# A change to a kernel

A Trainium2 kernel in Tile. Each change is traced through the code before it is run; then its result is given, and at the end why.

## The inputs

From the reference program:

~~~python
D_MODEL = 1024
BATCH = 1
SEQ = 2048
DEPTH = 1
HEAD_DIM = 64
ATT_WIDTH = D_MODEL // 2
N_ATT_HEADS = ATT_WIDTH // HEAD_DIM
DIL_PATTERNS = ((128, 1), (512, 4), (2048, 16))
POOL_WIDTH = D_MODEL - ATT_WIDTH
POOL_WINDOWS = (2, 4, 8, 16)
N_POOL_GROUPS = len(POOL_WINDOWS)
POOL_GROUP_DIM = POOL_WIDTH // N_POOL_GROUPS
IN_WIDTH = 3 * ATT_WIDTH + POOL_WIDTH
MIX_WIDTH = ATT_WIDTH + POOL_WIDTH
D_FF = ((8 * D_MODEL // 3 + 127) // 128) * 128
CONV_WIDTH = 3
PLE_DIM = 256
EPS = 1e-6
kernel_name = "hybrid_dilated_attn_multiscale_pool_block"
_drawn_inputs = setup_inputs
def setup_inputs(seed: int = 0) -> dict:
    key = jax.random.key(seed)
    ks = jax.random.split(key, 20)
    f32 = jnp.float32
    def nrm(k, shape, scale):
        return jax.random.normal(k, shape, f32) * scale
    return {
        "x": nrm(ks[0], (BATCH, SEQ, D_MODEL), 1.0),
        "p": nrm(ks[1], (DEPTH, BATCH, SEQ, PLE_DIM), 1.0),
        "ln_mix": 1.0 + nrm(ks[2], (DEPTH, D_MODEL), 0.02),
        "w_in": nrm(ks[3], (DEPTH, D_MODEL, IN_WIDTH), D_MODEL ** -0.5),
        "pool_w": nrm(ks[4], (DEPTH, N_POOL_GROUPS, POOL_GROUP_DIM, POOL_GROUP_DIM), POOL_GROUP_DIM ** -0.5),
        "pool_scale": 1.0 + nrm(ks[5], (DEPTH, POOL_WIDTH), 0.1),
        "w_out": nrm(ks[6], (DEPTH, MIX_WIDTH, D_MODEL), MIX_WIDTH ** -0.5),
        "ln_ffn": 1.0 + nrm(ks[7], (DEPTH, D_MODEL), 0.02),
        "w_up": nrm(ks[8], (DEPTH, D_MODEL, 2 * D_FF), D_MODEL ** -0.5),
        "conv_w": nrm(ks[9], (DEPTH, CONV_WIDTH, 2 * D_FF), CONV_WIDTH ** -0.5),
        "conv_b": nrm(ks[10], (DEPTH, 2 * D_FF), 0.02),
        "w_down": nrm(ks[11], (DEPTH, D_FF, D_MODEL), D_FF ** -0.5),
        "ln_ple": 1.0 + nrm(ks[12], (DEPTH, D_MODEL), 0.02),
        "w_ple_gate": nrm(ks[13], (DEPTH, D_MODEL, D_MODEL), D_MODEL ** -0.5),
        "w_ple": nrm(ks[14], (DEPTH, PLE_DIM, D_MODEL), PLE_DIM ** -0.5),
        "ln_final": 1.0 + nrm(ks[15], (D_MODEL,), 0.02),
    }
def setup_inputs(seed=0):
    import zlib
    import numpy as np
    out = dict(_drawn_inputs(seed))
    spreads = {}
    factors = {'ln_mix': 4.524, 'ln_ffn': 4.694, 'conv_b': 4.798, 'ln_ple': 8.0, 'ln_final': 2.861}
    for name, (base, spread) in spreads.items():
        noise = np.random.default_rng([zlib.crc32(name.encode()), seed]).standard_normal(out[name].shape)
        drawn = base * np.exp(spread * noise) if base else spread * noise
        out[name] = __import__('jax').numpy.asarray(drawn.astype(out[name].dtype))
    for name, factor in factors.items():
        out[name] = (out[name] * factor).astype(out[name].dtype)
    return out
~~~

## The kernel

This version passes the check below. Parts that the changes do not touch are left out, as marked.

~~~python
import itertools
import math
from contextlib import ExitStack
import concourse.bass as bass
import concourse.tile as tile
from concourse import mybir
from concourse.masks import make_identity
from concourse._compat import with_exitstack
F32 = mybir.dt.float32
F32R = mybir.dt.float32r
AF = mybir.ActivationFunctionType
ALU = mybir.AluOpType
PSUM = bass.MemoryType.PSUM
DRAM = bass.MemoryType.DRAM
P = 128
D = 1024
KD = D // P
S = 2048
H = 8
DH = 64
NPAIR = H // 2
FF = 2816
NF = FF // P
CH = 512
NCH = S // CH
NQ = S // P
PLE = 256
KP = PLE // P
EPS = 1e-6
BIG = 3.0e38
QSCALE = -(DH ** -0.5)
WINDOWS = (2, 4, 8, 16)
V_MIX, V_FFN, V_PLE, V_FIN = 0, 8, 16, 24
V_PS = 32
# ... lines 35 to 41 stand in the diff
    return ap.bitcast(F32)
def rdma(nc, dst, src):
    nc.sync.dma_start(fp(dst) if dst.dtype == F32R else dst, fp(src) if src.dtype == F32R else src)
class Ticker:
    def __init__(self):
        self.todo = []
    def later(self, n, fn):
        self.todo.append([n, fn])
    def tick(self):
        due = []
        for e in self.todo:
# ... lines 53 to 55 left out
        for e in due:
            self.todo.remove(e)
# ... lines 58 to 61 left out
def split(nc, hi, lo, src, low=None):
    nc.scalar.copy(hi, src)
    (low or nc.gpsimd).tensor_tensor(lo, src, fp(hi), op=ALU.subtract)
def mm3(nc, ps, wh, wl, ah, al, first, last, again=False):
    nc.tensor.matmul(ps, wh, ah, start=first, stop=False, skip_group_check=again)
    nc.tensor.matmul(ps, wh, al, start=False, stop=False, skip_group_check=again)
    nc.tensor.matmul(ps, wl, ah, start=False, stop=last, skip_group_check=again)
def rms_scale(nc, g, st, acc, n=CH):
# ... lines 70 to 77 left out
def inv_root(nc, g, st, nj):
    ms = g.tiny.tile([P, 4], F32, tag="ms", bufs=2, name="ms")
    nc.scalar.activation(ms[:, :nj], st[:, :nj], AF.Identity, bias=g.eps, scale=1.0 / D)
    pw = g.tiny.tile([P, 4], F32, tag="pw", bufs=8, name="pw")
    nc.gpsimd.tensor_tensor(pw[:, :nj], ms[:, :nj], g.mhalf[:, :nj], op=ALU.pow)
    return pw
def spread_prep(nc, g, pool, pw, n=CH):
    nj = n // P
    ph = g.tiny.tile([P, 4], F32R, tag="ph", bufs=2, name="ph")
    pl = g.tiny.tile([P, 4], F32, tag="pl", bufs=2, name="pl")
    nc.vector.tensor_copy(ph[:, :nj], pw[:, :nj])
    nc.vector.tensor_tensor(pl[:, :nj], pw[:, :nj], fp(ph[:, :nj]), op=ALU.subtract)
    dgs = []
    for part in (fp(ph), pl):
        dg = g.f32r_tile(pool).rearrange("p (a b) -> p a b", a=4)
        nc.vector.tensor_tensor(
            dg[:, :nj],
            g.ident[:, None, :].to_broadcast([P, nj, P]),
            part[:, :nj, None].to_broadcast([P, nj, P]),
            op=ALU.mult,
        )
        dgs.append(dg)
    return dgs
def spread(nc, pool, g, bc, dgs, n=CH):
    nj = n // P
    for i, dg in enumerate(dgs):
# ... lines 104 to 120 left out
def normed(nc, g, hi, lo, src, inv, col, eng=None):
    gain = g.vec[:, col : col + 1]
    (eng or nc.vector).tensor_tensor(src, src, inv, op=ALU.mult)
    nc.scalar.activation(hi, src, AF.Copy, scale=gain)
    nc.vector.scalar_tensor_tensor(lo, src, gain, fp(hi), op0=ALU.mult, op1=ALU.subtract)
ACFG = dict(nk=3, sc=5, ml=[[1,3,5,11],[1,3,5,7]], pq=[], ph=[1,2,4,8], fi=1, mn=[1,2],ld=4, lu=2, la=3, a0=1, low=[[[1, 0], [1, 1], [1, 1], [0, 0]], [[0, 0]] * 4, [[0, 0]] * 4], man=("PE", "ACT", "DVE", "POOL"))
EN = dict(PE=mybir.EngineType.PE, ACT=mybir.EngineType.Activation, DVE=mybir.EngineType.DVE, POOL=mybir.EngineType.Pool)
def phase_project(tc, g, xT, w_in, pool_w, rcnt):
    nc = tc.nc
    tk = g.ticker
    NZ, NV = 6, 3
    chunks = [(0, 256), (256, 256)] + [(t, CH) for t in range(CH, S, CH)]
    with ExitStack() as ctx:
        wres = ctx.enter_context(tc.tile_pool(name="a_w", bufs=1, reuse_waits="tile"))
        sb = ctx.enter_context(tc.tile_pool(name="a_sb", bufs=1, reuse_waits="tile"))
        psum = ctx.enter_context(tc.tile_pool(name="a_ps", bufs=6, space=PSUM, reuse_waits="tile"))
        psum1 = ctx.enter_context(tc.tile_pool(name="a_ps1", bufs=1, space=PSUM, reuse_waits="tile"))
        def small(name):
            return sb.tile([P, CH], F32, tag="raw", bufs=3, name=name)
# ... lines 140 to 147 left out
        def fetch(c, grp, k):
            i = (grp * KD + k) % 3 if c == 0 and grp < 3 else 0
            tag, bufs = (("raw", 3), ("wuh", 3), ("wul", 3))[i]
            raw = sb.tile([P, 512], F32R if i else F32, tag=tag, bufs=bufs, name=f"wr{grp}_{k}")
            raw = fp(raw) if i else raw
            nc.sync.dma_start(raw, w_in[k * P : (k + 1) * P, grp * 512 : (grp + 1) * 512])
            return raw
        def load_w(pool, raw, grp, k, tag, bufs, low=None):
# ... lines 156 to 163 left out
        held = {}
# ... lines 165 to 183 left out
            st.pw = rms_scale(nc, g, psum1.tile([P, CH], F32, tag="st", name="st"), st.acc, st.n)
            st.dgs = spread_prep(nc, g, sb, st.pw, st.n)
        def spread_(st):
            st.inv = spread(nc, None, g, psum1.tile([P, CH], F32, tag="st", name="bc"), st.dgs, st.n)[:, : st.n]
# ... lines 188 to 230 left out
        for c, (t0, n) in enumerate(chunks):
# ... lines 232 to 234 left out
            for gi, grp in enumerate((0, 1, 2, 3) if not final else (0, 1, 3, 2)):
# ... lines 236 to 241 left out
                for k in range(KD if not apart else 0):
# ... lines 243 to 280 left out
                    if c == 0 and gi == 0 and k == 4:
                        raw = small("pw_raw")
# ... lines 283 to 291 left out
                for j in range(nt):
                    if apart:
                        for k in range(KD):
                            js = slice(j * P, (j + 1) * P)
                            ah, al = cur.hn[k]
# ... lines 297 to 339 left out
def pool_branch(nc, g, sb, psum, c, q, ps, t0, n, tail, rc, pw_h, pw_l, zpair, final):
    HALO = 15
    w = WINDOWS[q]
    cs = slice(t0, t0 + n)
# ... lines 344 to 351 left out
    def means():
        cur, first, have, i = u, 0, 1, 0
        while have < w:
            nxt = sb.tile([P, HALO + CH], F32, tag=("sa", "sb")[i % 2], name="ws")
            first += have
            eng = nc.gpsimd if q in ACFG["pq"] and n == CH and have in ACFG["ph"] else nc.vector
# ... lines 358 to 378 left out
    def finish(dh, dlo):
        py = psum.tile([P, CH], F32, tag="py", name="py")[:, :n]
        mm3(nc, py, pw_h[:, q, :], pw_l[:, q, :], dh, dlo, True, True)
        sc = g.vec[:, V_PS + q : V_PS + q + 1]
        hi, lo = zpair("m", n)
        def emit():
            nc.scalar.activation(hi, py, AF.Copy, scale=sc)
            nc.vector.scalar_tensor_tensor(lo, py, sc, fp(hi), op0=ALU.mult, op1=ALU.subtract)
            nc.gpsimd.dma_start(fp(g.mh[4 + q][:, cs]), fp(hi))
            nc.gpsimd.dma_start(fp(g.ml[4 + q][:, cs]), fp(lo))
        g.ticker.later(1, emit)
    g.ticker.later(ACFG["ml"][1 if final else 0][q], means)
def tokens(t, n):
    return t[:, n // 4, :, 32 * (n % 4) : 32 * (n % 4) + 32]
def two_tiles(t, n):
    c, m = divmod(n, 4)
    if m:
        return t[:, c, :, 32 * m - 32 : 32 * m + 32].rearrange("p r (b j) -> p b r j", b=2)
# ... lines 397 to 411 stand in the diff
            pr, e = h // 2, h % 2
            rows = slice(DH * e, DH * e + DH)
            t.qhh = sb.tile([P, S], F32R, tag=f"qhh{e}", bufs=1, name=f"qhh{h}")
            t.qll = sb.tile([P, S], F32R, tag=f"qll{e}", bufs=1, name=f"qll{h}")
            t.qr = t.qhh.rearrange("p (c r) -> p r c", r=4)
            t.qlr = t.qll.rearrange("p (c r) -> p r c", r=4)
            t.ks = sb.tile([P, NCH, 4, P], F32R, tag=f"ks{e}", bufs=1, name=f"ks{h}")
            t.nb = sb.tile([P, 256], F32, tag=f"nb{e}", bufs=1, name=f"nb{h}")
            t.fb = sb.tile([P, 512], F32, tag=f"fb{e}", bufs=1, name=f"fb{h}")
            both = lambda z: z[pr][None, rows].to_broadcast([2, DH, S])
            return [
                (t.qhh, both(g.qh)),
                (t.ks.rearrange("p c r j -> p (c r j)"), g.kk[pr][:, rows].rearrange("a p c r j -> a p (c r j)")),
                (t.qll, both(g.ql)),
                (t.fb, far_b[h]),
                (t.nb, near_b[h]),
            ]
        near_v = g.vn.rearrange("n r j (p h) a d -> (r j) n p (h a d)", h=2)
# ... lines 430 to 440 stand in the diff
                pt = pairs[h // 2] = Shared()
                pt.st1 = mx.tile([P, 2, 2, NQ], F32, tag="st1", bufs=2, name="st1")
                pt.st3 = mx.tile([P, 4, 2, 2, 4], F32, tag="st3", bufs=2, name="st3")
                pt.s1 = mx.tile([P, S], F32, tag="s1", bufs=2, name="s1")
                pt.s3 = mx.tile([P, 4, CH], F32, tag="s3", bufs=2, name="s3")
            st = steps[s] = Shared()
            st.n = n = n - n % 4 + CFG["perm"][n % 4]
            st.t, st.pt, st.e = heads[h], pairs[h // 2], h % 2
            st.r, st.i = divmod(n, 4)
            st.nb, st.nf = min(n, 1) + 1, st.i + 1
            st.wn, st.wf = st.nb * P, st.nf * P
# ... lines 452 to 459 stand in the diff
            st.fv = ps_f.tile([P, CH], F32, tag="f", name="sf")[:, : st.wf]
            keys = t.ks[:, : st.nf, st.r, :]
            cl = slice(st.i * P, (st.i + 1) * P)
            nc.tensor.matmul(st.fv, t.qr[:, st.r, cl], keys, start=True, stop=False)
            nc.tensor.matmul(st.fv, t.qlr[:, st.r, cl], keys, start=False, stop=True)
        def near_scores(s):
# ... lines 466 to 470 left out
            keys = tokens(t.ks, n) if st.nb == 1 else two_tiles(t.ks, n)
            qs = slice(n * P, (n + 1) * P)
            nc.tensor.matmul(st.nv, t.qhh[:, qs], keys, start=True, stop=False, skip_group_check=True)
            nc.tensor.matmul(st.nv, t.qll[:, qs], keys, start=False, stop=True, skip_group_check=True)
        def near_max(s):
            st = steps[s]
            nc.vector.tensor_tensor_reduce(
                st.tt[:, st.ns], st.nv, st.t.nb[:, 256 - st.wn :], 1.0, BIG, ALU.add, ALU.min, st.nm1
            )
        def far_max(s):
            st = steps[s]
            nc.vector.tensor_tensor_reduce(
                st.tt[:, st.fs], st.fv, st.t.fb[:, 512 - st.wf :], 1.0, BIG, ALU.add, ALU.min, st.nm3
            )
        def near_exp(s):
            st = steps[s]
            nc.scalar.activation(st.ee[:, st.ns], st.tt[:, st.ns], AF.Exp, bias=st.nm1, scale=-1.0, accum_out=st.d1)
        def far_exp(s):
            st = steps[s]
# ... lines 490 to 496 stand in the diff
        def high(s):
            if s % 4 == 0:
                gr = groups[s // 4] = Shared()
                gr.h = sb.tile([P, 21, P], F32R, tag="pth", bufs=2, name="pth")
                gr.l = sb.tile([P, 21, P], F32R, tag="ptl", bufs=2, name="ptl")
            gr, st = groups[s // 4], steps[s]
            a, z = 2 - st.nb, 2 + st.nf
            b0 = 5 * st.i
            st.src = st.tp[:, a * P : z * P]
# ... lines 506 to 508 left out
        def low(s):
            st = steps.pop(s)
            nc.vector.tensor_tensor(st.dl, st.src, fp(st.dh), op=ALU.subtract)
        def near_pv(gi, kbs, first):
            gr, q0 = groups[gi], 4 * (gi % 4)
            for kb in kbs:
                if q0 + kb < 0:
                    continue
                m0, m1 = max(0, kb), min(3, kb + 1)
# ... lines 518 to 543 left out
        def halves_sum(dst, o, e):
            mine = slice(DH * e, DH * e + DH)
# ... lines 546 to 549 left out
        def values(v):
            gi, part = v // 4, v % 4
# ... lines 552 to 558 left out
        def values_b(v):
            gi, part = v // 4, v % 4
# ... lines 561 to 564 left out
        def fold(v):
            gi, part = v // 4, v % 4
# ... lines 567 to 571 left out
            mine = slice(DH * e, DH * e + DH)
# ... lines 573 to 577 left out
        def folded(v):
            while due:
                due.pop(0)()
        def stats(s):
            if (s + 1) % (2 * NQ) == 0:
                pr = s // (2 * NQ)
                if pr < NPAIR - 1:
                    mix_stats(nc, g, mx, ps_t, pr, pairs[pr])
                else:
                    last_near(nc, g, mx, ps_t, pairs[pr])
        def mix(s):
            for pr in range(NPAIR - 1):
                d = s - (pr + 1) * 2 * NQ
                if d == 1:
                    mix_stats_store(nc, g, pr, pairs[pr])
                if d == 4:
                    mix_stats_load(nc, g, mx, pr, pairs[pr])
                if d == CFG["m"][0]:
                    mix_lift(nc, g, mx, pairs[pr])
                if d == CFG["m"][1]:
                    mix_weights(nc, g, mx, pr, pairs[pr])
                for c in range(NCH):
# ... lines 600 to 612 stand in the diff
            for q in range(4):
                for which in ("v3", "v1"):
                    rdma(nc, *load_v(0, which, q))
# ... lines 616 to 622 stand in the diff
                    h, n = divmod(s, NQ)
                    if n == 1 and h + 1 < H:
                        queue += load_qk(h + 1)
                    if queue:
                        rdma(nc, *queue.pop(0))
# ... lines 628 to 638 stand in the diff
    pairs[NPAIR - 1].sel = sel
    return pairs[NPAIR - 1]
def mix_stats(nc, g, sb, psum, pr, pt):
    tp = psum.tile([P, 1024], F32, tag="t", name="tps")
    nc.tensor.transpose(tp[:64, :P], pt.st1.rearrange("p a e n -> p (a e n)"), g.ident)
    far = tp[:16, CH:].rearrange("p (c r) -> p r c", r=4)
    for r in range(4):
# ... lines 646 to 652 stand in the diff
    nc.scalar.dma_start(g.std[pr], pt.sx)
    nc.scalar.dma_start(g.stf[pr], pt.sy)
def mix_stats_load(nc, g, sb, pr, pt):
    q = nc.scalar
    pt.sn = sb.tile([P, 2, 2, 16], F32, tag="sn", name="sn")
    pt.sf = sb.tile([P, 2, 2, 16], F32, tag="sf", name="sf")
# ... lines 659 to 666 left out
def last_near(nc, g, sb, psum, pt):
    near = psum.tile([P, 1024], F32, tag="t", name="tpn")
    for a in range(2):
        for m in range(4):
            nc.tensor.transpose(
                near[:8, a * CH + m * P : a * CH + (m + 1) * P],
# ... lines 673 to 679 stand in the diff
    far = psum.tile([P, 1024], F32, tag="t", name="tpf")
    for a in range(2):
# ... lines 682 to 693 stand in the diff
        nc.vector.tensor_tensor(mx_, lo, mx_, op=ALU.subtract)
    yield
    for ex, _ in both:
        nc.scalar.activation(ex, ex, AF.Exp)
    yield
    for ex, dn in both:
        nc.vector.tensor_tensor(dn, ex, dn, op=ALU.mult)
    yield
    nc.vector.tensor_tensor(lo, pt.near[1], pt.far[1], op=ALU.add)
# ... lines 703 to 705 left out
    pt.w = []
    for ex, _ in both:
        hi, low = (sb.tile([P, CH], F32R, tag=f"wb{y}", bufs=2, name=f"w{y}")[:8] for y in range(2))
        nc.vector.tensor_tensor(ex, ex, lo, op=ALU.mult)
        nc.scalar.copy(hi, ex)
        nc.vector.tensor_tensor(low, ex, fp(hi), op=ALU.subtract)
        pt.w.append((hi, low))
    yield
def last_fetch(nc, ps, pt, c):
    sel = pt.sel[:, c].rearrange("p e d -> p (e d)")
# ... lines 716 to 721 left out
    lo = sb.tile([P, 2, 16], F32, tag="lo", name="lo")
    nc.vector.tensor_tensor(lo, sn[:, 0], st3[:, 0], op=ALU.min)
    pt.wts = sb.tile([P, 2, 2, 16], F32, tag="wts", name="wts")
# ... lines 725 to 728 left out
def mix_weights(nc, g, sb, pr, pt):
# ... lines 730 to 733 left out
    nc.vector.tensor_tensor(dn[:, 0], dn[:, 0], dn[:, 1], op=ALU.add)
    rs = sb.tile([P, 2, 16], F32, tag="rs", name="rs")
    nc.vector.reciprocal(rs, dn[:, 0])
    nc.vector.tensor_tensor(wts, wts, rs[:, None, :, :].to_broadcast([P, 2, 2, 16]), op=ALU.mult)
    nc.gpsimd.dma_start(
        g.wd[pr].rearrange("ae (i r) -> i ae r", r=16), wts.rearrange("p a e r -> p (a e) r")
    )
def mix_fetch(nc, g, sb, q, pr, pt, c, bufs=2):
    cs = slice(c * CH, (c + 1) * CH)
    wb = []
    for a in range(2):
        w = sb.tile([P, CH], F32, tag=f"wb{a}", bufs=bufs, name=f"wb{a}")
# ... lines 746 to 756 stand in the diff
        pt.s3.rearrange("p r i -> p i r")[:, c * P : c * P + P, :],
        wb[1].rearrange("p (i r) -> p i r", r=4),
        op=ALU.mult,
    )
    eng.tensor_tensor(m1, m1, m3, op=ALU.add)
    pt.m1 = m1
def mix_split(nc, eng, pt, hi, lo):
    eng.tensor_copy(hi, pt.m1)
# ... lines 765 to 772 stand in the diff
        q.dma_start(fp(g.ml[pr][:, cs]), fp(lo))
    return store
def phase_rest(tc, g, mxs, mx, last_pair, xT, pT, w_out, w_up, w_down, w_gate, w_ple, outT):
    nc = tc.nc
    tk = g.ticker
    NW = 5
    with ExitStack() as ctx:
        sb = ctx.enter_context(tc.tile_pool(name="c_sb", bufs=1, reuse_waits="tile"))
        ps = Shared()
        def open_banks(i):
            st = ExitStack()
            ps.two = st.enter_context(tc.tile_pool(name=f"c_ps2{i}", bufs=2, space=PSUM, reuse_waits="tile"))
            ps.one = st.enter_context(tc.tile_pool(name=f"c_ps1{i}", bufs=4, space=PSUM, reuse_waits="tile"))
            return st
        def bank(name):
            return ps.one.tile([P, CH], F32, tag="b1", name=name)
        def bank2(name):
            return ps.two.tile([P, 1024], F32, tag="b2", name=name)
        pctx = open_banks(0)
        def load_w(src, name, low=None, q=None):
            raw = sb.tile([P, 1024], F32, tag="raw", bufs=2, name="r" + name)
# ... lines 794 to 798 left out
        def load_w2(pool, src, name, low=None):
            raw = sb.tile([P, 1024], F32, tag="raw", bufs=2, name="r" + name)
# ... lines 801 to 806 left out
        g.f32r_tile = lambda pool: aux[0].tile([P, CH], F32R, tag="dg", bufs=2, name="dg")
# ... lines 808 to 813 left out
        cb = cctx.enter_context(tc.tile_pool(name="c_c", bufs=1, reuse_waits="tile"))
        aux[0] = cb
        ks = [4, 5, 6, 7, 0, 1, 2, 3]
        wo = {}
        def load_wo(k):
            name = f"wo{k}"
            low = nc.vector
# ... lines 821 to 830 left out
        todo = []
        HK = KD // 2
        raws, ts, W = {}, {}, {}
        NP = NF // 2
# ... lines 835 to 841 left out
                r0 = sb.tile([P, 1024], F32, tag="raw", bufs=2, name="ru")
                if i == 0:
                    r1 = sb.tile([P, 1024], F32, tag="raw", bufs=2, name="ru")
# ... lines 845 to 853 left out
        def sums_t(i, pool=None):
            if i < len(turns):
# ... lines 856 to 862 left out
                eng = nc.gpsimd
# ... lines 864 to 870 left out
                t4 = pool.tile([P, CH], F32, tag="xh1", bufs=10, name="t4") if pool else fb.tile([P, CH], F32, tag="t4", name="t4")
# ... lines 872 to 898 left out
        A = {}
# ... lines 900 to 903 left out
                [pool.tile([P, CH], F32R, tag=p, bufs=8, name=f"{p}{x}{k}") for x in "hl"] for k in range(KD // 2)
# ... lines 905 to 909 left out
        def prepare(half, pool, todo, nnt=6):
            c0 = 2 * half
            inv = {}
            def spread_one(c, dgs):
                bc = spread(nc, None, g, bank2("bc"), dgs)
                inv[c] = pool.tile([P, CH], F32, tag="inv", bufs=2, name="inv")
                nc.scalar.copy(inv[c], bc[:, :CH])
            def begin_one(c):
                dgs = spread_prep(nc, g, sb, g.pw[c])
                todo.insert(1, lambda: spread_one(c, dgs))
# ... lines 920 to 926 left out
            def step(k):
# ... lines 928 to 939 left out
                def sum_1():
# ... lines 941 to 944 left out
                    nc.vector.tensor_tensor(s1, t["a21"], t["a22"], op=ALU.add)
                    emit("s1", k, s1)
                def sum_3():
                    nc.vector.tensor_tensor(t["a21"], t["a11"], t["a21"], op=ALU.subtract)
                    emit("s3", k, t["a21"])
                def sum_2():
                    emit("a12", k, t["a12"])
                    nc.vector.tensor_tensor(t["a11"], t["s1"], t["a11"], op=ALU.subtract)
                    emit("s2", k, t["a11"])
                def sum_4():
                    nc.vector.tensor_tensor(t["a12"], t["a12"], t["a11"], op=ALU.subtract)
                    emit("s4", k, t["a12"])
                small = [lambda q=q: norm(q) for q in ("a11", "a21", "a22", "a12")] + [sum_1, sum_3, sum_2, sum_4]
                if half:
                    return [load] + small
                return [load] + [lambda x=x: (small[x](), small[x + 1]()) for x in range(0, 8, 2)]
            out = [lambda: begin_one(c0), lambda: begin_one(c0 + 1)]
            for k in range(KD // 2):
                out += step(k)
            return out
        def hn_tiles(c, k):
            hi = hnp.tile([P, CH], F32R, tag="hnh", bufs=16, name=f"hnh{c}_{k}")
            lo = hnp.tile([P, CH], F32R, tag="hnl", bufs=16, name=f"hnl{c}_{k}")
            return hi, lo
        def mix_tiles(c, k):
            mh = cb.tile([P, CH], F32R, tag="m", bufs=16, name=f"mh{c}_{k}")
            ml = cb.tile([P, CH], F32R, tag="m", bufs=16, name=f"ml{c}_{k}")
            return mh, ml
        def load_mix(c, k):
            cs = slice(c * CH, (c + 1) * CH)
            mh, ml = mix_tiles(c, k)
            rdma(nc, mh, g.mh[k][:, cs])
            rdma(nc, ml, g.ml[k][:, cs])
            return mh, ml
        def out_norm(c, acc):
            def one():
                g.pw[c] = rms_scale(nc, g, stat[0]("st"), acc)
                if c == 1:
                    todo.extend(prepare(0, np0, todo))
            tk.later(4, one)
# ... lines 985 to 991 stand in the diff
            def part(grp, kk):
# ... lines 993 to 1002 stand in the diff
                else:
                    two = [bank2(f"o{c}_{4 + 2 * j}") for j in range(2)]
# ... lines 1005 to 1011 stand in the diff
                tag, bufs = next(squares)
                return cb.tile([P, CH], F32R, tag=tag, bufs=bufs, name=name)
            def end(grp):
                for j in range(4):
                    jj = 4 * grp + j
                    nc.vector.tensor_tensor(xs[jj], pss[grp][j], xs[jj], op=ALU.add)
                    nc.scalar.dma_start(g.h1[jj][:, cs], xs[jj])
                    add_square(nc, cb, acc, xs[jj], jj == 0, tile=square_tile)
                    hs.append(xs[jj])
            if c == 0:
                with tc.manual_schedule(engines={EN["DVE"], EN["ACT"]}):
                    def mixed(cc):
                        mix_products(nc, g, mx, nc.vector, last_pair, cc)
                        if cc == 0:
                            mix[ks[7]] = mix_tiles(c, ks[7])
                            mix_split(nc, nc.vector, last_pair, *mix[ks[7]])
                        else:
                            stores.append(mix_store(nc, g, mx, nc.vector, nc.sync, NPAIR - 1, last_pair, cc))
# ... lines 1030 to 1050 left out
                    part(0, ks[4:7])
                    begin(1)
                    part(1, ks[:7])
                mxs.close()
                opa = octx.enter_context(tc.tile_pool(name="c_oa", bufs=1, side="right", reuse_waits="tile"))
                np0 = nctx.enter_context(tc.tile_pool(name="c_n0", bufs=1, side="right", reuse_waits="tile"))
                for grp in range(2):
                    part(grp, ks[7:])
                    end(grp)
            else:
                early = []
                if c == NCH - 1:
                    raw_load(0)
                    early = [("b11", "t2"), ("t1", "t3"), ("b22", "b21"), ("t4",)]
                for grp in range(2):
# ... lines 1066 to 1076 stand in the diff
                        sum_t4(0, cb)
                        keep_t(0)
                        keep_t4(0)
            out_norm(c, acc)
        while todo:
            todo.pop(0)()
# ... lines 1083 to 1087 left out
        opb = octx2.enter_context(tc.tile_pool(name="c_ob", bufs=1, side="right", reuse_waits="tile"))
        fb = fctx.enter_context(tc.tile_pool(name="c_f", bufs=1, reuse_waits="tile"))
        aux[0] = fb
        halo = fb.tile([P, 192], F32, tag="halo", name="halo")[:, : 4 * NF].rearrange("p (f t) -> p f t", t=2)
        def product(pst, p, i, w, first):
            wh, wl = W.pop((i, w))
            for k in range(HK):
                ksl = slice(k * P, (k + 1) * P)
                ah, al = A[p][k]
# ... lines 1097 to 1105 left out
        def conv_b(y, u, f, half):
# ... lines 1107 to 1109 left out
            hl = halo[:, f, :]
# ... lines 1111 to 1115 left out
        def add(dst, pst):
# ... lines 1117 to 1127 left out
                    t = fb.tile([P, CH], F32R if tag == "dg" else F32, tag=tag, bufs=bufs, name="nt" if tag == "nt" else "n" + tag)
# ... lines 1129 to 1141 left out
                        pool.tile([P, CH], F32R, tag=p, bufs=8, name=f"{p}{x}{k}") for x in "hl"
# ... lines 1143 to 1150 left out
        def first_units(n):
            raw = sb.tile([P, 1024], F32, tag="raw", bufs=2, name="rd")[:, :CH]
# ... lines 1153 to 1156 left out
            def rest():
                w = wtile()
                split(nc, w[:, :CH], w[:, CH:], raw, nc.vector)
                ah = opa.tile([P, CH], F32R, tag=tag, bufs=8, name="ah")
                al = opa.tile([P, CH], F32R, tag=tag, bufs=8, name="al")
# ... lines 1162 to 1167 left out
        def results(pr):
# ... lines 1169 to 1172 left out
            q, half, one, two = pr.f - NP, pr.half, first_f[0], pr.yg
            keep(half, "a12", q, two[:, lo_])
            keep(half, "a22", q, two[:, hi_])
            x = fp(fb.tile([P, CH], F32R, tag="dg", bufs=2, name="x"))
# ... lines 1177 to 1336 left out
        psd = dctx.enter_context(tc.tile_pool(name="c_psd", bufs=1, space=PSUM, reuse_waits="tile"))
        fd = dctx.enter_context(tc.tile_pool(name="c_fd", bufs=1, reuse_waits="tile"))
# ... lines 1339 to 1365 left out
                ah = fd.tile([P, CH], F32R, tag="ah", bufs=7, name="ah")
                al = fd.tile([P, CH], F32R, tag="al", bufs=7, name="al")
# ... lines 1368 to 1380 left out
        for n, (half, x, q) in enumerate(order):
# ... lines 1382 to 1417 left out
            if n == NP:
                octx.close()
                hnp = ctx.enter_context(tc.tile_pool(name="c_hn", bufs=1, side="right", reuse_waits="tile"))
# ... lines 1421 to 1439 left out
        db = ctx.enter_context(tc.tile_pool(name="c_d", bufs=1, reuse_waits="tile"))
# ... lines 1441 to 1445 left out
            raw = sb.tile([P, 1024], F32, tag="raw", bufs=2, name="rwp")
# ... lines 1447 to 1465 left out
        for i, (t0, n, off, row) in enumerate(pieces):
            cs = slice(t0, t0 + n)
            pp = []
            for k in range(KP):
                raw = db.tile([P, CH], F32, tag="nt", bufs=3, name="praw")[:, :n]
# ... lines 1471 to 1476 left out
            last = i == len(pieces) - 1
            hs, sqs, whole = [], [], []
            def gate(k, j, gp):
                js = slice(j * P, (j + 1) * P)
                hn = [a[:, off : off + n] for a in hn2[row, k]]
                mm3(nc, gp, wg[k][0][:, js], wg[k][1][:, js], *hn, k == 0, k == KD - 1)
            def embed(j, pl):
                js = slice(j * P, (j + 1) * P)
# ... lines 1485 to 1530 left out
            def one(n=n, acc=acc, hs=hs, cs=cs, sqs=sqs, whole=whole):
                dgs = spread_prep(nc, g, sb, rms_scale(nc, g, bank2("st"), [acc] + sqs, n), n)
# ... lines 1533 to 1549 left out
def tile_layer(ctx, tc, xT, pT, vec, w_in, pool_w, w_out, w_up, w_down, w_gate, w_ple, near_b, far_b, rcnt, outT, upto=9):
    nc = tc.nc
    g = Shared()
    cst = ctx.enter_context(tc.tile_pool(name="cst", bufs=1))
    dr = ctx.enter_context(tc.tile_pool(name="dr", bufs=1, space=DRAM))
    g.ident = cst.tile([P, P], F32, tag="ident", name="ident")
# ... lines 1556 to 1560 left out
    g.tiny = ctx.enter_context(tc.tile_pool(name="tiny", bufs=1))
    g.pw = {}
# ... lines 1563 to 1574 left out
    g.vn = dr.tile([NQ, 4, P // 4, H, 2, DH], F32R, tag="vn", name="vn")
    g.vf = dr.tile([4, NQ, P // 4, H, 2, DH], F32R, tag="vf", name="vf")
    g.mh = per(KD, [P, S], F32R, "mh")
    g.ml = per(KD, [P, S], F32R, "ml")
    g.std = per(NPAIR, [64, P], F32, "std")
    g.stf = per(NPAIR, [16, CH], F32, "stf")
    g.wd = per(NPAIR, [4, S], F32, "wd")
    g.op = [{p: per(KD // 2, [P, CH], F32, f"op{h}{p}") for p in ("a11", "a12", "a22", "s1", "s2", "s3", "s4")} for h in range(2)]
    g.td = per(NF, [P, S], F32, "td")
    g.oq = [{p: per(NF // 2, [P, CH], F32, f"oq{h}{p}") for p in ("a11", "a12", "a22", "s1", "s2", "s3", "s4")} for h in range(2)]
    g.dd = [{p: dr.tile([P, CH], F32, tag=f"dd{q}{p}", name=f"dd{q}{p}") for p in ("t1", "t2", "t3", "t4")} for q in range(NF // 2)]
    g.h1 = per(KD, [P, S], F32, "h1")
    g.h2 = per(KD, [P, S], F32, "h2")
    g.ticker = Ticker()
    with tc.manual_schedule(engines={mybir.EngineType.PE}):
        with tc.manual_schedule(engines={EN[e] for e in ACFG["man"]}):
            phase_project(tc, g, xT, w_in, pool_w, rcnt)
# ... lines 1592 to 1598 stand in the diff
                mxs.close()
    return g
_INS = ["xT", "pT", "vec", "w_in", "pool_w", "w_out", "w_up", "w_down", "w_gate", "w_ple", "near_b", "far_b", "rcnt"]
def _layout(i):
    import numpy as np
    c = np.ascontiguousarray
    f = np.float32
    def cols(a):
        return c(np.asarray(a).reshape(-1, P).T)
    by_r = np.arange(P).reshape(P // 4, 4).T.ravel()
    near = np.full((H, P, 256), BIG, f)
    far = np.full((H, P, 512), BIG, f)
    qi = np.arange(P)[:, None]
    dn = P + qi - np.arange(256)[None]
    df = 384 + qi - np.arange(512)[None]
# ... lines 1614 to 1617 left out
        near[h] = np.where((dn >= 0) & (dn <= P), sl * dn, BIG).astype(f)[:, np.r_[by_r, P + by_r]]
        b = 4 * sl * df - np.where(two & three, math.log(2.0), 0.0)
        far[h] = np.where(two | three, b, BIG).astype(f)
# ... lines 1621 to 1659 left out
~~~

## The check

Each version is built for the chip and then run in the instruction-level simulator with its race detector on. The run must end, and the outputs must be finite and agree with the reference within bounds. A version can fail by a data race, a semaphore race, a deadlock, NaN or inf, wrong values, a read of memory that it has not written, or a refusal by the build. The simulator fills memory that was never written with NaN and refuses most reads of bytes that still belong to an earlier tile. Tile gives a tile its slot at its first write; tiles of one tag take their slots in the order in which the code first writes them, while other ready work may be reordered; a deadlock over slots is found when the kernel is built.

## Change 1, to the kernel above

~~~diff
--- before.py
+++ after.py
@@ -35,7 +35,7 @@
 V_CW = 36
 V_CB = V_CW + 3 * 2 * NF
 V_N = V_CB + 2 * NF
-CFG = {"tt": 2, "ee": 2, 'ord': [['B', 0], ['M', 0], ['N', 0], ['S', 1], ['o', 7], ['F', 0], ['h', 2], ['nm', 0], ['p', 7], ['fm', 0], ['l', 2], ['T', 1], ['V', 6], ['W', 6], ['ne', 0], ['fe', 0]], 'perm': [3, 2, 1, 0], 'fp': [[0], [1], [2], [3]], 'np': [[0, -1], [1], [2], [3]], 'm': [9, 10, 13, 4, 6, 7]}
+CFG = {'ord': [['B', 0], ['E', 0], ['M', 0], ['N', 0], ['o', 7], ['F', 0], ['h', 2], ['nm', 0], ['p', 7], ['fm', 0], ['l', 2], ['T', 1], ['X', 0], ['V', 6], ['W', 6], ['S', 1], ['ne', 0], ['fe', 0]], 'perm': [3, 1, 2, 0], 'fp': [[0], [1], [2], [3]], 'np': [[0, -1], [1], [2], [3]], 'm': [9, 10, 13, 4, 6, 7]}
 class Shared:
     pass
 def fp(ap):
@@ -397,15 +397,17 @@
     flat = t.rearrange("p c r j -> p (c r j)")
     a = (c - 1) * CH + 96
     return flat[:, a : a + 2 * 416].rearrange("p (b s j) -> p b s j", b=2, j=32)[:, :, 0:13:4, :]
-def phase_attention(tc, g, mx, near_b, far_b):
+def phase_attention(tc, g, mx, near_b, far_b, xT, w_out):
     nc = tc.nc
     NS = H * NQ
+    FILL, ACTS = 15, {9: 0, 10: 1, 11: 2, 12: 3}
     with ExitStack() as ctx:
         sb = ctx.enter_context(tc.tile_pool(name="b_sb", bufs=1, reuse_waits="tile"))
         ps_n = ctx.enter_context(tc.tile_pool(name="b_n", bufs=1, space=PSUM, reuse_waits="tile"))
         ps_f = ctx.enter_context(tc.tile_pool(name="b_f", bufs=2, space=PSUM, reuse_waits="tile"))
-        ps_t = ctx.enter_context(tc.tile_pool(name="b_t", bufs=2, space=PSUM, reuse_waits="tile"))
+        ps_t = ctx.enter_context(tc.tile_pool(name="b_t", bufs=1, space=PSUM, reuse_waits="tile"))
         ps_o = ctx.enter_context(tc.tile_pool(name="b_o", bufs=1, space=PSUM, reuse_waits="tile"))
+        ps_x = ctx.enter_context(tc.tile_pool(name="b_x", bufs=1, space=PSUM, reuse_waits="tile"))
         heads, steps, groups, pairs = {}, {}, {}, {}
         def load_qk(h):
             t = heads[h] = Shared()
@@ -430,11 +432,11 @@
         far_v = g.vf.rearrange("r (b m) j (p h) a d -> r (m j) b p (h a d)", m=4, h=2)
         vals = {}
         def load_v(pr, which, q):
-            v = sb.tile([P, 4, 2, P], F32R, tag=which, bufs=4 + (which == "v1"), name=f"{which}_{pr}_{q}")
+            v = sb.tile([P, 4, 2, P], F32R, tag=which, bufs=4, name=f"{which}_{pr}_{q}")
             vals[pr, which, q] = v
             src = near_v[:, 4 * q : 4 * q + 4, pr, :] if which == "v1" else far_v[q, :, :, pr, :]
             return v.rearrange("p b h d -> p b (h d)"), src
-        V_STEPS = {n: (("v3", "v1")[x], q) for x in range(2) for q, n in enumerate(((24, 28, 32, 36), (19, 30, 34, 38))[x])}
+        V_STEPS = {n: (("v3", "v1")[x], q) for x in range(2) for q, n in enumerate(((24, 28, 32, 36), (30, 34, 38, 42))[x])}
         def begin(s):
             h, n = divmod(s, NQ)
             if s % (2 * NQ) == 0:
@@ -452,8 +454,7 @@
             st.ns, st.fs = slice(256 - st.wn, 256), slice(256, 256 + st.wf)
             st.nm1, st.nm3 = st.pt.st1[:, 0, st.e, n : n + 1], st.pt.st3[:, st.r, 0, st.e, st.i : st.i + 1]
             st.d1, st.d3 = st.pt.st1[:, 1, st.e, n : n + 1], st.pt.st3[:, st.r, 1, st.e, st.i : st.i + 1]
-            st.tt = sb.tile([P, 768], F32, tag="tt", bufs=CFG["tt"], name="tt")
-            st.ee = sb.tile([P, 768], F32, tag="ee", bufs=CFG["ee"], name="ee")
+            st.tt = st.ee = sb.tile([P, 768], F32, tag="ee", bufs=2, name="ee")
         def far_scores(s):
             st = steps[s]
             t = st.t
@@ -490,7 +491,10 @@
             nc.scalar.activation(st.ee[:, st.fs], st.tt[:, st.fs], AF.Exp, bias=st.nm3, scale=-1.0, accum_out=st.d3)
         def turn(s):
             st = steps[s]
-            st.tp = ps_t.tile([P, 1024], F32, tag="t", name="tp")
+            if st.nf > 2:
+                st.tp = ps_t.tile([P, 1024], F32, tag="t", name="tp")
+            else:
+                st.tp = ps_t.tile([P, CH], F32, tag="u", name="tp")
             for b in range(2 - st.nb, 2 + st.nf):
                 bs = slice(b * P, (b + 1) * P)
                 nc.tensor.transpose(st.tp[:, bs], st.ee[:, bs], g.ident)
@@ -600,13 +604,66 @@
                     if d == CFG["m"][2] + CFG["m"][3] * c:
                         mix_fetch(nc, g, mx, nc.gpsimd, pr, pairs[pr], c)
                     if d == CFG["m"][2] + CFG["m"][3] * c + CFG["m"][4]:
-                        mix_products(nc, g, mx, nc.gpsimd, pairs[pr], c)
+                        mix_in_place(nc, nc.gpsimd, pairs[pr], c)
                     if d == CFG["m"][2] + CFG["m"][3] * c + CFG["m"][5]:
                         mix_store(nc, g, mx, nc.gpsimd, nc.gpsimd, pr, pairs[pr], c)()
+        parts = [(c, j) for c in range(1, NCH) for j in range(KD)]
+        acts, held, fills = {}, {}, {}
+        def load_acts(c, k):
+            acts[c, k] = [mx.tile([P, CH], F32R, tag=f"xa{k}{a}", name=f"xa{k}{a}") for a in "hl"]
+            for t, m in zip(acts[c, k], (g.mh, g.ml)):
+                rdma(nc, t, m[4 + k][:, c * CH : (c + 1) * CH])
+        def fill_loads(s):
+            u, j = divmod(s - FILL, 4)
+            if s in ACTS:
+                load_acts(1, ACTS[s])
+            if 0 <= u + 1 < len(parts) and j == 0:
+                held["raw"] = mx.tile([P, 4, P], F32, tag="xr", name="xr")
+                o = parts[u + 1][1]
+                nc.sync.dma_start(held["raw"], w_out[4 * P :, o * P : (o + 1) * P].rearrange("(k p) n -> p k n", p=P))
+            if 0 < u <= len(parts) and j == 0:
+                c, o = parts[u - 1]
+                nc.sync.dma_start(g.h1[o][:, c * CH : (c + 1) * CH], fills.pop(u - 1).x)
+            if 0 <= u < len(parts):
+                c, o = parts[u]
+                if j == 1:
+                    fl = fills[u]
+                    fl.x = mx.tile([P, CH], F32, tag="xx", bufs=2, name="xx")
+                    nc.sync.dma_start(fl.x, xT[o, :, c * CH : (c + 1) * CH])
+                if o == KD - 1 and c + 1 < NCH and j > 0:
+                    for k in range(4)[slice(*((0, 1), (1, 2), (2, 4))[j - 1])]:
+                        load_acts(c + 1, k)
+        def fill_split(s):
+            u, j = divmod(s - FILL, 4)
+            if 0 <= u + 1 < len(parts):
+                raw = held["raw"].rearrange("p k n -> p (k n)") if j > 1 else None
+                if j == 2:
+                    hi = held["next"] = mx.tile([P, CH], F32R, tag="xh", bufs=2, name="xh")
+                    nc.gpsimd.tensor_copy(hi, raw)
+                if j == 3:
+                    hi, lo = held["next"], mx.tile([P, CH], F32R, tag="xl", name="xl")
+                    nc.gpsimd.tensor_tensor(lo, raw, fp(hi), op=ALU.subtract)
+                    held[u + 1] = hi, lo
+        def fill(s):
+            u, j = divmod(s - FILL, 4)
+            if not 0 <= u < len(parts) or j == 3:
+                return
+            c, o = parts[u]
+            if j == 0:
+                fills[u] = Shared()
+                fills[u].ps = ps_x.tile([P, CH], F32, tag="x", name="x")
+            hi, lo = held[u]
+            mine = [(k, w, a) for k in range(4) for w, a in ((hi, 0), (hi, 1), (lo, 0))]
+            for n, (k, w, a) in list(enumerate(mine))[4 * j : 4 * j + 4]:
+                nc.tensor.matmul(fills[u].ps, w[:, k * P : (k + 1) * P], acts[c, k][a], start=n == 0, stop=n == 11)
+            if j == 2:
+                held.pop(u)
+        def fill_out(s):
+            u, j = divmod(s - FILL, 4)
+            if 0 <= u < len(parts) and j == 3:
+                fl = fills[u]
+                nc.vector.tensor_tensor(fl.x, fl.ps, fl.x, op=ALU.add)
         near_bank = []
-        sel = mx.tile([8, NCH, 2, DH], F32R, tag="sel", name="sel")
-        for c in range(NCH):
-            nc.vector.tensor_copy(sel[:, c], g.ident[:8, c : 8 : NCH, None].to_broadcast([8, 2, DH]))
         with tc.manual_schedule(engines=set(EN.values())):
             for dst, src in load_qk(0):
                 rdma(nc, dst, src)
@@ -616,7 +673,7 @@
             queue = []
             stages = {
                 "F": far_scores, "N": near_scores, "fm": far_max, "nm": near_max, "fe": far_exp, "ne": near_exp,
-                "T": turn, "h": high, "l": low, "V": values, "W": values_b, "S": stats, "M": mix, "o": fold, "p": folded, "B": begin
+                "T": turn, "h": high, "l": low, "V": values, "W": values_b, "S": stats, "M": mix, "X": fill, "E": fill_out, "o": fold, "p": folded, "B": begin
             }
             for s in range(NS + 10):
                 if s < NS:
@@ -628,11 +685,17 @@
                     for pr in range(1, NPAIR):
                         if s - 2 * NQ * (pr - 1) in V_STEPS:
                             rdma(nc, *load_v(pr, *V_STEPS[s - 2 * NQ * (pr - 1)]))
+                fill_loads(s)
+                fill_split(s)
+                if s == NS:
+                    sel = mx.tile([P, CH], F32R, tag="xh", bufs=2, name="sel")[:8].rearrange("p (c e d) -> p c e d", c=NCH, e=2)
+                    for c in range(NCH):
+                        nc.vector.tensor_copy(sel[:, c], g.ident[:8, c : 8 : NCH, None].to_broadcast([8, 2, DH]))
                 if s == NS + 2:
                     last_far(nc, g, mx, ps_t, pairs[NPAIR - 1])
                     pieces = pairs[NPAIR - 1].pieces = last_weights(nc, mx, pairs[NPAIR - 1])
                 for nm, lag in CFG["ord"]:
-                    if 0 <= s - lag < NS or nm == "M":
+                    if 0 <= s - lag < NS or nm in "MXE":
                         stages[nm](s - lag)
                 for _ in range({NS + 3: 3, NS + 4: 2, NS + 5: 1}.get(s, 0)):
                     next(pieces)
@@ -646,7 +709,7 @@
         nc.tensor.transpose(far[:, r, :], pt.st3[:, r].rearrange("p a e i -> p (a e i)"), g.ident)
     sx = sb.tile([64, P], F32, tag="sx", name="sx")
     nc.vector.tensor_copy(sx, tp[:64, :P])
-    sy = sb.tile([16, CH], F32, tag="sy", name="sy")
+    sy = sb.tile([P, CH], F32, tag="ah", bufs=2, name="sy")[:16]
     nc.vector.tensor_copy(sy, tp[:16, CH:])
     pt.sx, pt.sy = sx, sy
 def mix_stats_store(nc, g, pr, pt):
@@ -673,7 +736,7 @@
                 pt.st1[:, a].rearrange("p e (i m) -> p m e i", m=4)[:, m],
                 g.ident,
             )
-    pt.near = [sb.tile([16, CH], F32, tag="sy", name="nr")[:8], sb.tile([P, CH], F32, tag="m3", bufs=1, name="nr")[:8]]
+    pt.near = [sb.tile([P, CH], F32, tag=t, name="nr")[:8] for t in ("xl", "xa1l")]
     for a in range(2):
         nc.vector.tensor_copy(pt.near[a], near[:8, a * CH : (a + 1) * CH])
 def last_far(nc, g, sb, psum, pt):
@@ -682,12 +745,12 @@
         out = far[:8, a * CH : (a + 1) * CH].rearrange("p (j r) -> p r j", r=4)
         for r in range(4):
             nc.tensor.transpose(out[:, r, :], pt.st3[:, r, a].rearrange("p e i -> p (e i)"), g.ident)
-    pt.far = [sb.tile([8, CH], F32, tag="fr", bufs=2, name="fr") for _ in range(2)]
+    pt.far = [sb.tile([P, CH], F32, tag=t, name="fr")[:8] for t in ("xa0h", "xa0l")]
     for a in range(2):
         nc.scalar.copy(pt.far[a], far[:8, a * CH : (a + 1) * CH])
 def last_weights(nc, sb, pt):
     both = (pt.near, pt.far)
-    lo = sb.tile([P, CH], F32, tag="m1", bufs=1, name="lo")[:8]
+    lo = sb.tile([P, CH], F32, tag="xa1h", name="lo")[:8]
     nc.vector.tensor_tensor(lo, pt.near[0], pt.far[0], op=ALU.min)
     yield
     for mx_, _ in both:
@@ -746,11 +809,14 @@
         q.dma_start(w, g.wd[pr][2 * a : 2 * a + 2, None, cs].to_broadcast([2, DH, CH]))
         wb.append(w)
     pt.__dict__.setdefault("wb", {})[c] = wb
+def mix_in_place(nc, eng, pt, c):
+    products(nc, eng, pt, c, pt.wb[c])
 def mix_products(nc, g, sb, eng, pt, c):
+    products(nc, eng, pt, c, [sb.tile([P, CH], F32, tag=t, name="m") for t in ("xa2h", "xa2l")])
+def products(nc, eng, pt, c, to):
     cs = slice(c * CH, (c + 1) * CH)
     wb = pt.wb.pop(c)
-    m1 = sb.tile([P, CH], F32, tag="m1", bufs=1, name="m1")
-    m3 = sb.tile([P, CH], F32, tag="m3", bufs=1, name="m3")
+    m1, m3 = to
     eng.tensor_tensor(m1, pt.s1[:, cs], wb[0], op=ALU.mult)
     eng.tensor_tensor(
         m3.rearrange("p (i r) -> p i r", r=4),
@@ -765,8 +831,11 @@
     eng.tensor_tensor(lo, pt.m1, fp(hi), op=ALU.subtract)
 def mix_store(nc, g, sb, eng, q, pr, pt, c):
     cs = slice(c * CH, (c + 1) * CH)
-    hi = sb.tile([P, CH], F32R, tag="ah", bufs=3, name="ah")
-    lo = sb.tile([P, CH], F32R, tag="al", bufs=3, name="al")
+    if pr == NPAIR - 1 and c == NCH - 1:
+        hi, lo = (sb.tile([P, CH], F32R, tag=t, name=t) for t in ("xa3h", "xa3l"))
+    else:
+        hi = sb.tile([P, CH], F32R, tag="ah", bufs=2, name="ah")
+        lo = sb.tile([P, CH], F32R, tag="al", bufs=2, name="al")
     mix_split(nc, eng, pt, hi, lo)
     def store():
         q.dma_start(fp(g.mh[pr][:, cs]), fp(hi))
@@ -985,7 +1054,8 @@
         for c in range(NCH):
             cs = slice(c * CH, (c + 1) * CH)
             split_at = 7 if c == 0 else 8
-            mix = {k: load_mix(c, k) for k in ks[:split_at]}
+            kc = ks if c == 0 else ks[4:]
+            mix = {k: load_mix(c, k) for k in kc[:split_at]}
             acc = new_acc()
             hs, xs = [], []
             pss = []
@@ -993,10 +1063,11 @@
                 for k in kk:
                     for j in range(4):
                         js = slice((4 * grp + j) * P, (4 * grp + j + 1) * P)
-                        mm3(nc, pss[grp][j], wo[k][0][:, js], wo[k][1][:, js], *mix[k], k == ks[0], k == ks[-1])
+                        mm3(nc, pss[grp][j], wo[k][0][:, js], wo[k][1][:, js], *mix[k], k == kc[0], k == kc[-1])
                     tk.tick()
-                    if todo:
-                        todo.pop(0)()
+                    for _ in range(2):
+                        if todo:
+                            todo.pop(0)()
             def begin(grp):
                 if grp == 0:
                     pss.append([bank(f"o{c}_{j}") for j in range(4)])
@@ -1005,7 +1076,7 @@
                     pss.append([two[j // 2][:, (j % 2) * CH : (j % 2 + 1) * CH] for j in range(4)])
                 for j in range(4):
                     x = cb.tile([P, CH], F32, tag="xh1", bufs=10, name=f"xc{c}")
-                    nc.sync.dma_start(x, xT[4 * grp + j, :, cs])
+                    nc.sync.dma_start(x, g.h1[4 * grp + j][:, cs] if c else xT[4 * grp + j, :, cs])
                     xs.append(x)
             squares = itertools.cycle((("sq", 1), ("dg", 2), ("dg", 2)))
             def square_tile(name):
@@ -1066,11 +1137,10 @@
                     begin(grp)
                     if grp and early:
                         for q, names in enumerate(early):
-                            part(grp, ks[q : q + 1])
+                            part(grp, kc[q : q + 1])
                             split_w(0, *names)
-                        part(grp, ks[len(early) :])
                     else:
-                        part(grp, ks)
+                        part(grp, kc)
                     end(grp)
                     if grp == 0 and early:
                         sums_t(0, np0)
@@ -1592,7 +1662,7 @@
         if upto > 1:
             mxs = ExitStack()
             mx = mxs.enter_context(tc.tile_pool(name="b_mx", bufs=1, side="right", reuse_waits="tile"))
-            last = phase_attention(tc, g, mx, near_b, far_b)
+            last = phase_attention(tc, g, mx, near_b, far_b, xT, w_out)
             if upto > 2:
                 phase_rest(tc, g, mxs, mx, last, xT, pT, w_out, w_up, w_down, w_gate, w_ple, outT)
             else:
~~~

### Trace

1. Hunks in order.
- CFG: `tt`/`ee` keys go, `E` and `X` stages join, `S` moves after `W`, `perm` becomes `[3, 1, 2, 0]`.
- Signature and pools: `ps_t` bufs 2 to 1, new `ps_x` (one bank), constants FILL and ACTS.
- `load_v`: tag v1 bufs 5 to 4, with later load steps.
- `begin`: `st.tt = st.ee`, one tag `ee`, bufs 2.
- `turn`: tag `t` (2 banks) if nf > 2, else tag `u` (1 bank).
- Fill functions: tags xa*, xr, xx, xh, xl; bank `x`; partial sums into `g.h1`.
- Last-pair tiles and `sel` move onto fill tags; `mix_in_place` works in the wb tiles; ah/al bufs 3 to 2.
- `phase_rest`: `kc = ks[4:]` for c > 0, `begin` reads `g.h1`, `part` pops two todo entries per k.
- Caller passes xT and w_out.

2. PSUM in attention. Before: n 1, f 2, t 2x2, o 1 = 8 banks, given one tag per hidden use. After: 1 + 2 + (2 + 1) + 1 + 1 = 8. In `turn`, nf <= 2 means blocks up to 4, so 4*128 = 512 columns, one bank. It fits.

3. Does single-buffered `t` deadlock against `stats`? `stats(s-1)` runs after `T` of step s-1, whose `high`/`low` come one iteration later. Original n%4 = 3 maps by `perm[3] = 0` to i = 0, nf = 1, so that step holds `u`. The latest `t` belongs to step s-2 (n%4 = 2, nf = 3), and `h`/`l` at lag 2 were emitted before `T`. `mix_stats` copies its tile out on DVE at once, before the next `T`. `last_near` at s = 128 and `last_far` at 130 follow likewise. The pattern t,u,t,u also gives each tile its `h`/`l` before reuse. Closed.

4. Is the merged `ee` tile reused too early? Step s first writes it in `nm(s)`; with two slots it needs step s-2 released, and `T(s-2)` was emitted in iteration s-1. The exp is elementwise in place, and `turn` reads only blocks 2-nb to 2+nf, which `nm` and `fm` wrote. Closed.

5. v1 with four slots: pair pr block q is last used at relative s = 28+4q at the latest (block -1 of the next group, lag 6); its successor loads at 30+4q and is first used at 40+4q. Closed by `(30, 34, 38, 42)`.

6. Fill, first unit: s = 11 loads xr for u+1 = 0, s = 13 writes xh, s = 14 writes xl and `held[0]`, s = 15 starts bank x. ACTS 9 to 12 load k = 0..3 of c = 1. Matmul indices: j=0 takes 0..3, j=1 4..7, j=2 8..11, start at 0, stop at 11. `x` loads at j=1 after `fills[u]` exists, `E` adds at j=3, the store is at the next j=0. The single `xl` is rewritten at j=3 after its last read at j=2. Middle, c 1 to 2 at u = 7: k=0 reloads at j=1 (its indices 0..2 were issued at j=0), k=1 at j=2 (3..5 issued), k=2,3 at j=3 (all issued). Last: u = 23 ends at s = 110, and s = 111 stores. `nm in "MXE"` lets E and X run with their own range tests. Operands: GpSimd touches only SBUF, and DVE reads one PSUM input. The products (hi,0),(hi,1),(lo,0) equal `mm3`'s. Rows `w_out[4 * P :]` pair with `g.mh[4 + k]`, which `pool_branch` wrote. Closed.

7. Reused tags: `sel` takes xh at s = 128, `near` takes xl and xa1l, `far` xa0*, `lo` xa1h, products xa2*, the last store xa3*. Fill ended at 111, so every earlier holder is done, and no tag repeats against a live tile. `mix_in_place`: the result sits in wb0 until d = 13+4c+7; the two-slot wb is refetched at 13+4(c+2) = 13+4c+8. Closed.

8. SBUF during attention: added 16 (xa) + 2 + 4 + 4 + 2 = 28 KiB; removed tt 6, v1 4, m1/m3 4, ah/al 4, sy 2, fr 4, sel 2 = 26 KiB. Net +2 KiB; hidden allocations prevent a total. In `phase_rest` the mx pool is larger by 28-16 = 12 KiB until `mxs.close()`, also not summable. This stays a residual risk.

9. `phase_rest`, values: for c > 0, `g.h1` holds x plus the k = 4..7 products, and `kc = [0,1,2,3]` adds the rest with start at 0 and stop at 3. The fills cover c = 1..3 and all eight j. The rewrite of `g.h1` in `end` follows the read through the same x tile. Closed.

10. The ticks. Before, a group of c > 0 had 8 ticks; now 4. `out_norm(1, acc)` does `tk.later(4, one)`. The Ticker's countdown lines are left out; taking n as the number of ticks, `one` fires at the fourth tick of c = 2. `part(0, kc)` gives exactly four, so it fires on the last k of group 0. There `todo.extend(prepare(0, np0, todo))` runs, and the new `for _ in range(2)` pops `begin_one(0)`, then `begin_one(1)`. The first insert(1) gives [begin 1, spread 0, load...]; the second gives [spread 0, spread 1, load...]. Both spreads remain when group 0 ends. Work already in todo would only delay them.

11. Where do the spreads land? `begin(1)` makes `two = [bank2(...) for j in range(2)]`, both of tag b2 in `ps.two`, bufs 2. `part(1, kc)` first issues `mm3` for k = 0 into all four halves, so both slots are taken at that first write. Then the tick, then two pops: `spread_one` calls `bank2("bc")`, a third b2 tile. Its first write, a PE matmul, needs a slot released. The release of o2_4 needs `end(1)`'s DVE add, which needs the k = 3 matmul with stop.

12. Can PE run those later matmuls first? `if upto > 1:` stands inside `tc.manual_schedule(engines={mybir.EngineType.PE})`, so PE keeps code order: spread 0, then k = 1, 2, 3. The spread waits for `end(1)`, and `end(1)` waits for matmuls behind the spread. That is a cycle.

13. Is this a miscount that the old code shared? Before, with one pop per tick: `one` and begin 0 at tick 4, begin 1 at tick 5, spread 0 at tick 6, spread 1 at tick 7, all within group 0's eight ticks, whose accumulators use `bank(...)` from `ps.one`. The b2 slots were then free. Two pops per tick do not restore that, since nothing is in todo before tick 4. If the Ticker fired one tick later, `one` itself would also run inside group 1.

14. Weighing. Attention, the fills and the values close. SBUF space in the two phases is a lesser possible fault. The b2 slot cycle at c = 2, group 1, does not depend on timing, because code order on PE and the order of first writes fix it; the remaining doubt is the unprinted Ticker lines. The forecast is a deadlock over PSUM slots, found when the kernel is built.

Verdict before the run: it deadlocks (chance of passing: 17 in 100).

### Result

The version deadlocked.

~~~text
DeadlockException: Deadlock detected!
Tile ru_9316 (needed by I-9318, InstDMACopy from kernel.py::918) is waiting for a slot of tag 'raw' of pool 'c_sb' (bufs=2); all of that tag's slots are held by ru_9036, ru_9037.
Tile dg_8841 (needed by I-8842, InstTensorTensor from kernel.py::93) is waiting for a slot of tag 'dg' (without tag= or offset=, a tile's tag is its name) of pool 'c_c' (bufs=2); all of that tag's slots are held by dg_8833, dg_8835.
Tile t4_9172 (needed by I-9173, InstTensorTensor from kernel.py::945) is waiting for a slot of tag 'xh1' of pool 'c_c' (bufs=10); all of that tag's slots are held by xc2_8768, xc2_8770, xc2_8865, xc2_8867, xc2_8869, xc2_8871, xc3_9044, xc3_9046, xc3_9048, xc3_9050.
Tile bc_8885 (needed by I-8886, InstMatmult from kernel.py::104) is waiting for a slot of tag 'b2' of pool 'c_ps20' (bufs=2); all of that tag's slots are held by o2_4_8863, o2_6_8864.
If the tiles on a line above must be live at the same time, raise bufs= for their tag or give some of them another tag.
  line 1726, in kernel: with tile.TileContext(nc) as tc:
~~~

## Trying a fix

Steps 10 to 12 found it: `bc_8885` is `spread_one`'s third `b2` tile, while `o2_4_8863` and `o2_6_8864` await `end(1)`; twelve numbers after `xc2_8871` fit one k. The `raw`, `dg` and `xh1` lines likely follow. Both spreads must precede `begin(1)`.

~~~diff
--- before.py
+++ after.py
@@ -1051,5 +1051,5 @@
                 if c == 1:
                     todo.extend(prepare(0, np0, todo))
-            tk.later(4, one)
+            tk.later(2 if c == 1 else 4, one)
         for c in range(NCH):
             cs = slice(c * CH, (c + 1) * CH)
~~~

At c = 2, `one` and both begins fall on tick 2 and both spreads on tick 3, inside group 0, whose accumulators use `b1`. The `b2` tiles then wait only for earlier work. Of 24 entries, 14 are popped in c = 2 and 8 in c = 3's group 0, against 21 in all by then before the change. Other chunks keep their delay. A hidden slot order, SBUF space or a race not reached before remains the risk; a pass is likelier than not. Chance of passing: 72 in 100.

The patched version passed the check.

The run confirms the order fault and its cure for the check; the patched version was not run on a chip. It gives up two ticks of delay at c = 1. "Both spreads must precede `begin(1)`" is too strong: for the `b2` slots, after `end(1)` would do. "twelve numbers after `xc2_8871`" is loose arithmetic: bc_8885 comes fourteen after it, and twelve numbers lie between 8872 and 8885. The tick counts rest on the left-out Ticker lines.

## Why change 1 failed

The rule comes from the code and the message: under a `manual_schedule` that lists PE, a PE instruction that waits for a slot cannot be passed by the PE instructions behind it in code order that would lead to its release.

Before the change, eight ticks per group protected these lines. The fourth tick still left four ticks of group 0, enough for both begins and both spreads at one pop each, while the accumulators came from `ps.one`.

On a chip. The build stops while the instructions are being ordered, so no program exists and nothing reaches a chip.

The trace in hindsight. The forecast was right, and steps 10 to 12 decided it. Step 10 assumed that the Ticker's left-out countdown fires at the fourth tick. The message supports that, since dg_8841 is numbered before o2_4_8863 and bc_8885 after it. The trace did not foresee the waits on `dg`, `raw` and `xh1`, which are likely knock-on waits.

Step 8 could not form the SBUF totals. The patched version changes no pool or tag, so its pass also settles the doubt over space for the check.

To carry over. When a change shortens a loop that drains a deferred work list, or drains it faster, replay ticks and pops to find which group each deferred item lands in. Where the engine keeps code order, each tag that the item writes there needs a slot that is free or whose release does not wait for the item or for work behind it in that order.
